# A change to a kernel

A Trainium2 kernel in Tile for eight cores. Each change is traced through the code before it is run; then its result is given, and at the end why.

## The inputs

From the reference program:

~~~python
D_MODEL = 1024
BATCH = 1
SEQ = 512
DEPTH = 2
PLE_DIM = 256
GRID_W = 64
EPS = 1e-6
ROPE_THETA = 10000.0
HA = 4
DH_A = 64
DV_A = 2 * DH_A
WIDTH_A = HA * DV_A
QBLK = 128
CB = 512
CONV_W = 31
HC = 8
DC = 64
WIDTH_C = HC * DC
NA_KR = 8
NA_KC = 16
D_FF = int(math.ceil(8 * D_MODEL / 3 / 256) * 256)
COLS = [
    HA * 2 * DH_A,
    HA * 2 * DH_A,
    WIDTH_A,
    2 * CB,
    WIDTH_C,
    WIDTH_C,
    WIDTH_C,
    3 * D_MODEL,
]
SPLITS = list(np.cumsum(COLS)[:-1].tolist())
D_IN = int(sum(COLS))
kernel_name = "hybrid_diffattn_conformer_natten_block"
_drawn_inputs = setup_float32
def setup_float32(seed: int = 0) -> dict:
    key = jax.random.key(0)
    ks = iter(jax.random.split(key, 32))
    L, D = DEPTH, D_MODEL
    def nrm(shape, scale):
        return jax.random.normal(next(ks), shape, jnp.float32) * scale
    def gain(shape):
        return 1.0 + nrm(shape, 0.02)
    return {
        "x": nrm((BATCH, SEQ, D), 1.0),
        "p": nrm((DEPTH, BATCH, SEQ, PLE_DIM), 1.0),
        "norm_mix": gain((L, D)),
        "w_in": nrm((L, D, D_IN), D ** -0.5),
        "lam_q1": nrm((L, DH_A), 0.1),
        "lam_k1": nrm((L, DH_A), 0.1),
        "lam_q2": nrm((L, DH_A), 0.1),
        "lam_k2": nrm((L, DH_A), 0.1),
        "subln_g": gain((L, DV_A)),
        "conv_w": nrm((L, CONV_W, 1, CB), CONV_W ** -0.5),
        "conv_b": nrm((L, CB), 0.02),
        "cln_g": gain((L, CB)),
        "cln_b": nrm((L, CB), 0.02),
        "rpb": nrm((L, HC, 2 * NA_KR - 1, 2 * NA_KC - 1), 0.02),
        "w_br_a": nrm((L, WIDTH_A, D), WIDTH_A ** -0.5),
        "w_br_b": nrm((L, CB, D), CB ** -0.5),
        "w_br_c": nrm((L, WIDTH_C, D), WIDTH_C ** -0.5),
        "w_o": nrm((L, D, D), D ** -0.5),
        "norm_ffn": gain((L, D)),
        "w_ffn_gate": nrm((L, D, D_FF), D ** -0.5),
        "w_ffn_up": nrm((L, D, D_FF), D ** -0.5),
        "w_ffn_down": nrm((L, D_FF, D), D_FF ** -0.5),
        "norm_ple": gain((L, D)),
        "w_ple_in": nrm((L, PLE_DIM, D), PLE_DIM ** -0.5),
        "w_ple_gate": nrm((L, D, D), D ** -0.5),
        "norm_final": gain((D,)),
    }
def setup_float32(seed=0):
    import zlib
    import numpy as np
    out = dict(_drawn_inputs(seed))
    spreads = {}
    factors = {'norm_mix': 2.743,
     'subln_g': 5.781,
     'conv_b': 3.297,
     'cln_g': 5.805,
     'cln_b': 6.187,
     'rpb': 8.0,
     'norm_ffn': 3.454,
     'norm_ple': 8.0,
     'norm_final': 2.804}
    for name, (base, spread) in spreads.items():
        noise = np.random.default_rng([zlib.crc32(name.encode()), seed]).standard_normal(out[name].shape)
        drawn = base * np.exp(spread * noise) if base else spread * noise
        out[name] = __import__('jax').numpy.asarray(drawn.astype(out[name].dtype))
    for name, factor in factors.items():
        out[name] = (out[name] * factor).astype(out[name].dtype)
    return out
def setup_inputs():
    return {k: jnp.asarray(v).astype(jnp.bfloat16) for k, v in setup_float32(0).items()}
~~~

## The kernel

This version passes the check below. Parts that the changes do not touch are left out, as marked.

~~~python
import math
import numpy as np
import ml_dtypes
import concourse.bass as bass
from concourse import mybir
L, S, D, FF = 2, 512, 1024, 2816
F = 352
EPS = 1e-6
CORES = ("core_a", "core_b", "hbm")
# ... lines 10 to 15 stand in the diff
GROUP = [list(range(8))]
HALF = 256
def input_shard_spec():
    return {
# ... lines 20 to 38 left out
C2 = 0.37524426
def _constants():
    bf = ml_dtypes.bfloat16
    tok = np.arange(S)
# ... lines 43 to 46 left out
    ident = np.eye(128)
    rot = np.zeros((128, 128))
    for m in range(128):
        if m % 64 < 32:
            rot[m + 32, m] = -1.0
# ... lines 52 to 57 left out
    i2 = np.concatenate([np.eye(64), np.eye(64)], 0)
    mask = np.zeros((128, 3, 8, 32))
    for kind, (j, c0) in enumerate(((0, 0), (1, 8), (3, 32))):
        for wi in range(16):
            w = 16 * j + wi
            cs = min(max(w - 8, 0), 48)
# ... lines 64 to 66 left out
    cb = np.concatenate([ident, rot, col, i2, mask.reshape(128, 768)], 1).astype(bf)
# ... lines 68 to 71 left out
    cf = np.concatenate([ident * C2, rot, np.ones((128, 128))], 1).astype(np.float32)
    return cb, hot.astype(bf).reshape(16, 1024), tab, cf
def kernel(tc, ins, outs):
    nc = tc.nc
    cb_np, hot_np, tab_np, cf_np = _constants()
    cb_d = nc.inline_tensor(cb_np, name="cb")
    hot_d = nc.inline_tensor(hot_np, name="hot")
    tab_d = nc.inline_tensor(tab_np, name="tab")
    cf_d = nc.inline_tensor(cf_np, name="cf")
# ... lines 81 to 83 left out
    par = pid % 2
    pools = []
    def pool(name, bufs, space=None):
        cm = tc.sbuf_pool(name=name, bufs=bufs) if space is None else (
            tc.psum_pool(name=name, bufs=bufs) if space == "psum" else
            tc.tile_pool(name=name, bufs=bufs, space=bass.MemoryType.DRAM))
        pools.append(cm)
        return cm.__enter__()
    cst = pool("cst", 1)
    wts = pool("wts", 1)
    rcv = pool("rcv", 1)
    wk = pool("wk", 2)
    ps = pool("ps", 1, "psum")
    dr = pool("dr", 1, "dram")
    def mm(name, shape=None, dt=F32):
        return ps.tile(shape or [128, 512], dt, name=name, tag="mm", bufs=5)
    def tpt(name, shape, dt=BF):
        return ps.tile(shape, dt, name=name, tag="tp", bufs=2)
    def stt(name, shape):
        return ps.tile(shape, F32, name=name, tag="st", bufs=1)
    nc.scalar.preload_act_table_set("exp_and_others")
    xg_ = ins["x"][0].rearrange("(r w) d -> w r d", w=64)
# ... lines 106 to 121 stand in the diff
    loads = []
    NFREE = 27
    def load(out, in_):
        d = nc.sync.dma_start(out=out, in_=in_)
        loads.append(d)
        if len(loads) > NFREE:
            tc.add_manual_dep(d.ins, loads[-3].ins.name, mybir.DependencyInfo(
                mybir.DependencyClass.Sync, mybir.DependencyReason.DATA), reason="loads in flight")
    win, wbra, wbc, wo, wg, wu, wd, wpi, wpg = ([None] * L for _ in range(9))
# ... lines 131 to 133 left out
    PACK = {"a": ("ag", 0), "g": ("ag", 64), "qc": ("qkc", 0), "kc": ("qkc", 64), "vc": ("vv", 0), "v": ("vv", 64)}
    def load_win(l, names):
        w = ins["w_in"][l]
        win[l] = win[l] or {}
        for nm, c0, off, n in SEGS:
            if nm not in names:
                continue
            pk, o = PACK.get(nm, (nm, 0))
            if pk not in win[l]:
                win[l][pk] = wts.tile([128, 8, 192 if pk == "vv" else 128], BF, name=f"w_{pk}{l}", tag=f"w_{pk}")
            t = win[l][pk]
            width = 512 if c0 < 4096 else 1024
            wv = w[:, c0:c0 + width].rearrange("(k p) c -> p k c", p=128)
            for a in range(n // 64):
                b = 8 // (n // 64)
                load(out=t[:, a * b:(a + 1) * b, o:o + n], in_=wv[:, a * b:(a + 1) * b, bass.ds(off, n)])
    MIXSEGS = ("k", "q", "a", "g", "qc", "kc", "vc", "v")
    GATESEGS = ("g0", "g1", "g2")
# ... lines 152 to 161 stand in the diff
        wgu = wts.tile([128, 2, 8, F], BF, name=f"wgu{l}", tag="wgu")
        wg[l] = wgu[:, 0]
        wu[l] = wgu[:, 1]
        for a in range(4):
            for b, nm in enumerate(("w_ffn_gate", "w_ffn_up")):
                load(out=wgu[:, b, 2 * a:2 * a + 2], in_=ins[nm][l].rearrange("(k p) c -> p k c", p=128)[:, 2 * a:2 * a + 2])
        wd[l] = wts.tile([128, 3, D], BF, name=f"wd{l}", tag="wd")
# ... lines 169 to 175 stand in the diff
    def load_p(l):
        t = cst.tile([128, 4, 256], BF, name=f"prow{l}", tag="prow")
        pv = ins["p"][l, 0].rearrange("(r w) d -> w r d", w=64)
        for i in range(4):
            load(out=t[:, i, :], in_=pv[16 * i:16 * i + 16])
# ... lines 181 to 192 stand in the diff
        nc.sync.dma_start(out=tab[:, a], in_=tab_d[:, a, :])
    load_win(0, ("qc", "kc", "vc", "v"))
    cwr = cst.tile([16, L, 128], BF, name="cwr")
    nc.vector.memset(cwr[:], 0.0)
    for l in range(L):
        w = ins["conv_w"][l].rearrange("t a c -> (t a c)")
# ... lines 199 to 202 left out
    g.dma_start(out=pad[:, 16:16 + 465], in_=ins["rpb"][:, 0].rearrange("l a b -> l (a b)"))
    shf = cst.tile([16, L, 15, 48], BF, name="shf")
    for l in range(L):
        pbase = pad[l, :]
        g.dma_start(out=shf[:, l], in_=bass.AP(pbase.tensor, pbase.offset, [[1, 16], [31, 15], [1, 48]]))
    hot = cst.tile([16, 8, 128], BF, name="hot")
    g.dma_start(out=hot[:].rearrange("p a b -> p (a b)"), in_=hot_d[:, :])
    g.dma_start(out=rows[8:9, :], in_=ins["norm_mix"][1:2, bass.ds(pid * 128, 128)])
    g.dma_start(out=rows[9:11, :], in_=ins["norm_ffn"][:, :])
    g.dma_start(out=rows[11:13, :], in_=ins["norm_ple"][:, :])
    g.dma_start(out=rows[13:14, :], in_=ins["norm_final"][:].rearrange("(a b) -> a b", a=1))
    g.dma_start(out=rows[14:16, :], in_=ins["subln_g"][:, :])
    g.dma_start(out=rows[16:18, 0:64], in_=ins["conv_b"][:, :])
    g.dma_start(out=rows[18:20, 0:64], in_=ins["cln_g"][:, :])
    g.dma_start(out=rows[20:22, 0:64], in_=ins["cln_b"][:, :])
    for i, nm in enumerate(("lam_q1", "lam_k1", "lam_q2", "lam_k2")):
        g.dma_start(out=rows[22 + 2 * i:24 + 2 * i, 0:64], in_=ins[nm][:, :])
    load_win(0, GATESEGS)
    load_mid(0)
    load_p(0)
    load_ffn(0)
    def rsqrt_s(v, n, nm, col=False):
        y = wk.tile([128, n], F32, name=f"y_{nm}", tag=f"nwy{n}", bufs=3)
        t = wk.tile([128, n], F32, name=f"t_{nm}", tag=f"nwt{n}", bufs=3)
        nc.vector.tensor_scalar(out=y[:].bitcast(I32), in0=v.bitcast(I32), scalar1=-0.5, scalar2=1597463007.0,
                                op0=ALU.mult, op1=ALU.add)
        if n == 1:
            nc.vector.scalar_tensor_tensor(out=t[:], in0=y[:], scalar=v, in1=y[:], op0=ALU.mult, op1=ALU.mult)
        else:
# ... lines 232 to 241 stand in the diff
    nc.vector.tensor_copy(vec0[:], vp[:])
    ssl = cst.tile([128, 4], F32, name="ssl")
    def row_square(i):
        jk = wk.tile([128, D], BF, name="jk", tag="dee")
        nc.scalar.activation(jk[:], xrow[:, i, :], ACTF.Square, accum_out=ssl[:, i:i + 1])
# ... lines 247 to 260 stand in the diff
    rs0 = rsqrt_s(ssl[:], 4, "x0")
    def bcast(rs, i0, nm):
        bp = stt("bp", [128, HALF])
        for i in range(2):
            nc.tensor.matmul(bp[:, 128 * i:128 * i + 128], lhsT=rs[:, i0 + i:i0 + i + 1].to_broadcast([128, 128]),
                             rhs=identf, start=True, stop=True)
        rb = wk.tile([128, HALF], F32, name="rb_" + nm, tag="rb", bufs=5)
        nc.scalar.copy(rb[:], bp[:])
        return rb
    xres = cst.tile([128, S], F32, name="xres")
    def setup_res():
        xp = tpt("xp", [128, S])
        for i in range(4):
            nc.tensor.transpose(xp[:, 128 * i:128 * i + 128], xrow[:, i, bass.ds(pid * 128, 128)], ident)
        nc.scalar.copy(xres[:], xp[:])
    zp = cst.tile([128, 544], BF, name="zp")
    nc.vector.memset(zp[:], 0.0)
    an = []
    for j in range(4):
        wdt = 256 if j in (0, 3) else 384
        t = cst.tile([128, wdt], BF, name=f"an{j}")
        if wdt == 384:
            nc.gpsimd.memset(t[:], 0.0)
        an.append(t)
    vec = cst.tile([128, 32], F32, name="vec")
    nlam = cst.tile([128, 2], F32, name="nlam")
    subg = cst.tile([128, 2], F32, name="subg")
    gfin = cst.tile([128, 1], F32, name="gfin")
    hgb = cst.tile([64, 4], F32, name="hgb")
    def setup_small():
# ... lines 291 to 297 stand in the diff
        nc.tensor.matmul(lp[:], lhsT=onesf[0:64, :], rhs=prod[:], start=True, stop=True)
        le = cst.tile([128, 4], F32, name="le")
        nc.scalar.activation(le[:], lp[:], ACTF.Exp)
        nc.vector.tensor_tensor(out=nlam[:], in0=le[:, 2:4], in1=le[:, 0:2], op=ALU.subtract)
        nc.vector.tensor_scalar(out=gfin[:], in0=vec[:, 13:14], scalar1=C2, scalar2=None, op0=ALU.mult)
        nc.vector.tensor_scalar(out=hgb[:], in0=vec[0:64, 18:22], scalar1=0.5, scalar2=None, op0=ALU.mult)
        for l in range(L):
            li = 0.8 - 0.6 * math.exp(-0.3 * l)
            nc.vector.tensor_scalar(out=nlam[:, l:l + 1], in0=nlam[:, l:l + 1], scalar1=-li, scalar2=None, op0=ALU.add)
            nc.vector.tensor_scalar(out=subg[:, l:l + 1], in0=vec[:, 14 + l:15 + l], scalar1=(1.0 - li) * C2, scalar2=None, op0=ALU.mult)
    cdiag, bm = [None] * L, [None] * L
    def setup_mixers(l):
        cp = tpt("cp", [128, 16])
        nc.tensor.transpose(cp[:], cwr[:, l, :], ident[0:16, 0:16])
        cw = cst.tile([128, 16], BF, name=f"cw{l}")
        nc.vector.tensor_copy(cw[:], cp[:])
        dg = cst.tile([128, 16, 64], BF, name=f"dg{l}")
        nc.gpsimd.tensor_tensor(out=dg[:], in0=i2.unsqueeze(1).to_broadcast([128, 16, 64]),
                                in1=cw[:].unsqueeze(2).to_broadcast([128, 16, 64]), op=ALU.mult)
        cdiag[l] = dg
        bp = mm("bt", [128, 8, 48])
        for r in range(8):
            nc.tensor.matmul(bp[:], lhsT=hot[:, r, :], rhs=shf[:, l, r:r + 8, :], start=(r == 0), stop=(r == 7))
        t = cst.tile([128, 3, 8, 32], BF, name=f"bm{l}")
        for kind, o in enumerate((16, 8, 0)):
            nc.vector.tensor_tensor(out=t[:, kind], in0=bp[:, :, o:o + 32], in1=mask[:, kind], op=ALU.add)
        bm[l] = t
    pin = [None] * L
    def ple_in(l):
        pT = wk.tile([128, 2, S], BF, name="pT", tag="dee")
        for k in range(2):
            tp = mm("ptp", [128, S], BF)
            for i in range(4):
                nc.tensor.transpose(tp[:, 128 * i:128 * i + 128], prow[l][:, i, 128 * k:128 * k + 128], ident)
            nc.scalar.copy(pT[:, k, :], tp[:])
        pp = mm("pp")
        for k in range(2):
            nc.tensor.matmul(pp[:], lhsT=wpi[l][:, k, :], rhs=pT[:, k, :], start=(k == 0), stop=(k == 1))
# ... lines 336 to 350 stand in the diff
    cc = coll.__enter__()
    def gather(key, src, pat="R p f -> S p R f", how="repeat", dst=None):
        dst = R[key][:] if dst is None else dst
        sem = cc.sems[semof[key]]
        inc = cc.remote_dma_broadcast_einops(dst, src, remote_sem=sem, **{how: pat})
        cc.wait_inc(sem, inc, acquire=[dst])
    def hs(h):
        return slice(HALF * h, HALF * h + HALF)
    def sigm(out, t, v):
        nc.vector.scalar_tensor_tensor(out=out, in0=t, scalar=1.0, in1=v, op0=ALU.add, op1=ALU.mult)
    def send_main(key, l, h, gvec):
        xgb = wk.tile([128, HALF], BF, name="xgb", tag="xgb")
        nc.vector.tensor_scalar(out=xgb[:], in0=xres[:, hs(h)], scalar1=gvec, scalar2=None, op0=ALU.mult)
        gather((key, l, h), xgb[:])
    def send_stats(key, l, h):
        sq = wk.tile([128, HALF], BF, name="sq", tag="sq")
        nc.scalar.activation(sq[:], xres[:, hs(h)], ACTF.Square)
        sp = stt("sp", [128, 2])
        for i in range(2):
            nc.tensor.matmul(sp[:, i:i + 1], lhsT=sq[:, 128 * i:128 * i + 128], rhs=onecol, start=True, stop=True)
# ... lines 371 to 379 stand in the diff
        if anchor is not None:
            after(red, anchor)
        return rsqrt_s(v[:], 2, key)
# ... lines 383 to 415 stand in the diff
            else:
                self.RS[h] = rs0[:, 2 * h:2 * h + 2]
                self.RB[h] = bcast(rs0, 2 * h, "x0")
# ... lines 419 to 431 stand in the diff
            nc.vector.tensor_tensor(out=t2[:], in0=rp[:], in1=sinv, op=ALU.mult)
            nc.vector.tensor_tensor(out=dst, in0=t1[:], in1=t2[:], op=ALU.add)
        def krot(self, h):
            self.rope(self.kb[h], HALF, tab[:, 0, hs(h)], tab[:, 1, hs(h)], self.kr[:, hs(h)])
        def qrot(self, h):
# ... lines 437 to 443 stand in the diff
            nc.scalar.activation(sg[:], tn[64:128, :], ACTF.Tanh, scale=0.5)
            zf = wk.tile([64, HALF], BF, name="zf", tag="zf")
            sigm(zf[:], sg[:], tn[0:64, :])
            for dup in range(2):
                zv = zp[64 * dup:64 * dup + 64, 15 - dup:15 - dup + 512].rearrange(
                    "p (r w) -> p w r", w=64)[:, 32 * h:32 * h + 32, :]
                zs_ = zf[:].rearrange("p (w r) -> p w r", r=8)
                if dup == 0:
                    nc.vector.tensor_copy(zv, zs_)
# ... lines 453 to 459 stand in the diff
            nc.vector.tensor_tensor(out=self.qk[:, 1, hs(h)], in0=t[64:128, :], in1=rb[64:128, :], op=ALU.mult)
        def v(self, h, i):
            t = mm("vp_", [128, 192])
# ... lines 463 to 475 stand in the diff
            l = self.l
            cvp = mm("cvp", [64, S])
            for i in range(16):
                nc.tensor.matmul(cvp[:], lhsT=cdiag[l][:, i, :], rhs=zp[:, 2 * i:2 * i + S], start=(i == 0), stop=(i == 15))
            self.z2 = z2 = wk.tile([64, S], F32, name="z2", tag="z2", bufs=1)
            self.zs = zs = wk.tile([128, S], BF, name="zs", tag="zs", bufs=1)
            nc.scalar.activation(z2[:].rearrange("p (w r) -> p w r", r=8), cvp[:].rearrange("p (r w) -> p w r", w=64),
                                 ACTF.Identity, bias=vec[0:64, 16 + l:17 + l], scale=0.5)
            nc.vector.tensor_copy(zs[0:64, :], z2[:])
            nc.scalar.activation(zs[64:128, :], z2[:], ACTF.Square)
        def cstat(self):
            sp = stt("csp", [128, 4, 2])
            for i in range(4):
                nc.tensor.matmul(sp[:, i, :], lhsT=self.zs[:, 128 * i:128 * i + 128], rhs=sel2, start=True, stop=True)
            sv = wk.tile([128, 4, 2], F32, name="csv", tag="csv", bufs=1)
# ... lines 491 to 497 stand in the diff
            after(red, anchor)
            cv = wk.tile([128, 4], F32, name="cv", tag="cv", bufs=1)
            nc.vector.tensor_tensor(out=cv[:], in0=ct[:, 0, :], in1=ct[:, 0, :], op=ALU.mult)
            nc.vector.tensor_tensor(out=cv[:], in0=ct[:, 1, :], in1=cv[:], op=ALU.subtract)
# ... lines 502 to 508 stand in the diff
            for a in range(2):
                for i in range(2):
                    nc.tensor.matmul(rp_[:, a, 128 * i:128 * i + 128],
                                     lhsT=self.cyb[:, a, 2 * h + i:2 * h + i + 1].to_broadcast([128, 64]),
                                     rhs=identf, start=True, stop=True)
# ... lines 514 to 522 stand in the diff
                self.ys[h] = wk.tile([128, 384], BF, name="ysend", tag="ysend")
            return self.ys[h]
        def nscore(self, h):
            l, qk = self.l, self.qk
            sp_ = mm("nsp", [128, 2, 256])
            c0s = (0, 8, 24, 32)
            for jj in range(2):
                j = 2 * h + jj
                kind = (0, 1, 1, 2)[j]
                nc.tensor.matmul(sp_[:, jj, :], lhsT=ident, rhs=bm[l][:, kind].rearrange("p r c -> p c r"),
                                 start=True, stop=False)
                last = nc.tensor.matmul(sp_[:, jj, :], lhsT=qk[:, 0, 128 * j:128 * j + 128],
                                 rhs=qk[:, 1, 8 * c0s[j]:8 * c0s[j] + 256], start=False, stop=True)
            nm = wk.tile([128, 2], F32, name="nm", tag="nm")
            nc.vector.tensor_reduce(out=nm[:], in_=sp_[:], axis=AX.X, op=ALU.max, negate=True)
            sm = wk.tile([128, 2], F32, name="sm", tag="sm")
            ee = wk.tile([128, 2, 256], BF, name="ee", tag="ee")
            for jj in range(2):
                nc.scalar.activation(ee[:, jj, :], sp_[:, jj, :], ACTF.Exp, bias=nm[:, jj:jj + 1],
# ... lines 542 to 551 left out
        def nT(self, j):
            ch = self.CH[j]
            tp = tpt("ntp", [128, len(ch), 128])
            for a in range(len(ch)):
                nc.tensor.transpose(tp[:, a, :], an[j][:, 128 * a:128 * a + 128], ident)
            self.nn[j] = at = wk.tile([128, 3, 128], BF, name="nat", tag="nat")
            nc.vector.tensor_copy(at[:, 0:len(ch), :], tp[:])
        def nAV(self, j):
            ch = self.CH[j]
            if j % 2 == 0:
                self.yo = mm("yo", [64, HALF])
            for a, c in enumerate(ch):
                nc.tensor.matmul(self.yo[:, 128 * (j % 2):128 * (j % 2) + 128], lhsT=self.vv[:, c, 0:64],
# ... lines 565 to 567 left out
        def dscore(self, h):
            sm = wk.tile([128, 2], F32, name="dsm", tag="dsm")
            nm = wk.tile([128, 2], F32, name="dnm", tag="dnm")
            ee = wk.tile([128, 2, 512], BF, name="dee", tag="dee")
            for c in range(2):
# ... lines 573 to 579 stand in the diff
            nc.vector.reciprocal(r1[:], sm[:, 1:2])
            nc.vector.scalar_tensor_tensor(out=r1[:], in0=r1[:], scalar=sm[:, 0:1], in1=nlam[:, self.l:self.l + 1],
                                           op0=ALU.mult, op1=ALU.mult)
            dg = wk.tile([128, 128], BF, name="ddg", tag="ddg")
            nc.vector.tensor_scalar(out=dg[:], in0=ident, scalar1=r1[:], scalar2=None, op0=ALU.mult)
            nc.vector.scalar_tensor_tensor(out=s0[:, 0:1], in0=sm[:, 0:1], scalar=EPS, in1=sm[:, 0:1], op0=ALU.mult, op1=ALU.mult)
            self.dd[h] = (ee, dg, s0)
        def dT(self, h):
            ee, dg, s0 = self.dd[h]
            tp = tpt("dtp", [128, 4, 128], F32)
            for a in range(4):
                ks = slice(128 * a, 128 * a + 128)
                nc.tensor.matmul(tp[:, a, :], lhsT=ee[:, 0, ks], rhs=ident, start=True, stop=False)
                i = nc.tensor.matmul(tp[:, a, :], lhsT=ee[:, 1, ks], rhs=dg[:], start=False, stop=True)
            at = wk.tile([128, 4, 128], BF, name="dat", tag="dat")
            nc.scalar.copy(at[:], tp[:])
            self.dd[h] = (at, s0)
            return i
        def dAV(self, h):
            op = mm("dop", [128, 128])
            for a in range(4):
                i = nc.tensor.matmul(op[:], lhsT=self.dd[h][0][:, a, :], rhs=self.vv[:, a, 64:192], start=(a == 0), stop=(a == 3))
            sq = wk.tile([128, 128], BF, name="dsq", tag="dsq")
            vs = wk.tile([128, 1], F32, name="dvs", tag="dvs")
            nc.scalar.activation(sq[:], op[:], ACTF.Square, accum_out=vs[:])
# ... lines 605 to 611 stand in the diff
            tp2 = tpt("dtp2", [128, 128])
            nc.tensor.transpose(tp2[:], self.dd[h][:], ident)
            nc.scalar.activation(self.ysend(h)[:, 0:128], tp2[:], ACTF.Copy, scale=subg[:, self.l:self.l + 1])
        def send_y(self, h):
            gather(("y", self.l, h), self.ysend(h)[:])
        def branches(self, h, mid=None):
            l, yr = self.l, R["y", self.l, h]
            pa = mm("pa", [128, HALF])
# ... lines 620 to 622 left out
            pb = mm("pb", [128, HALF])
            for k in range(8):
                nc.tensor.matmul(pb[:], lhsT=wbc[l][0:64, k, :], rhs=yr[0:64, k, 128:384], start=(k == 0), stop=(k == 7))
            if mid:
                mid()
            pc = mm("pc", [128, HALF])
            for k in range(8):
                nc.tensor.matmul(pc[:], lhsT=wbc[l][64:128, k, :], rhs=yr[64:128, k, 128:384], start=(k == 0), stop=(k == 7))
            us = []
            for b, pt in enumerate((pa, pb, pc)):
                u = wk.tile([128, HALF], F32, name=f"u{b}", tag="f1", bufs=9)
                sigm(u[:], self.tg[h][:, b, :], pt[:])
                us.append(u)
                if b == 1:
                    nc.vector.tensor_tensor(out=us[0][:], in0=us[0][:], in1=us[1][:], op=ALU.add)
            ms = wk.tile([128, HALF], BF, name="ms", tag="ms")
            nc.vector.tensor_tensor(out=ms[:], in0=us[0][:], in1=us[2][:], op=ALU.add)
            gather(("m", l, h), ms[:])
        def wo(self, h):
            l = self.l
            t = mm("wop", [128, HALF])
            for k in range(8):
                nc.tensor.matmul(t[:], lhsT=wo[l][:, k, :], rhs=R["m", l, h][:, k, :], start=(k == 0), stop=(k == 7))
            nc.vector.scalar_tensor_tensor(out=xres[:, hs(h)], in0=t[:], scalar=0.5, in1=xres[:, hs(h)],
                                           op0=ALU.mult, op1=ALU.add)
            send_main("x2", l, h, vec[:, 9 + l:10 + l])
        def gu(self, h, i):
# ... lines 650 to 665 left out
            th = wk.tile([128, HALF], F32, name="fth", tag="f1", bufs=9)
# ... lines 667 to 669 left out
        def down(self, h, q):
            l = self.l
            if q == 0:
                self.ds = wk.tile([128, 8, HALF], BF, name="dsend", tag="big")
# ... lines 674 to 680 left out
            if q % 2 == 0:
                nc.scalar.copy(self.ds[:, 2 * q:2 * q + 2, :], pd[:])
            else:
                nc.vector.tensor_copy(self.ds[:, 2 * q:2 * q + 2, :], pd[:])
            if q == 3:
                gather(("d", l, h), self.ds[:], "R p S f -> S p R f", "rearrange")
        def x3(self, h):
            l = self.l
            t = mm("dsum", [128, HALF])
            for k in range(8):
                nc.tensor.matmul(t[:], lhsT=ident, rhs=R["d", l, h][:, k, :], start=(k == 0), stop=(k == 7))
            dx = wk.tile([128, HALF], F32, name="dx", tag="f1", bufs=9)
            nc.vector.tensor_tensor(out=dx[:], in0=t[:], in1=self.frs[h][:], op=ALU.mult)
            nc.vector.scalar_tensor_tensor(out=xres[:, hs(h)], in0=dx[:], scalar=0.5, in1=xres[:, hs(h)],
                                           op0=ALU.mult, op1=ALU.add)
            send_main("x3", l, h, vec[:, 11 + l:12 + l])
        def ple(self, h):
            l = self.l
            t = mm("pgp", [128, HALF])
            for k in range(8):
                m = nc.tensor.matmul(t[:], lhsT=wpg[l][:, k, :], rhs=R["x3", l, h][:, k, :], start=(k == 0), stop=(k == 7))
                if k == 0:
                    rs = rstd_rows("x3", l, h, m)
            rb = bcast(rs, 0, "x3")
            th = wk.tile([128, HALF], F32, name="pth", tag="f1", bufs=9)
            nc.vector.tensor_tensor(out=th[:], in0=t[:], in1=rb[:], op=ALU.mult)
            nc.scalar.activation(th[:], th[:], ACTF.Tanh, scale=0.5)
            sigm(th[:], th[:], pin[l][:, hs(h)])
            nc.vector.tensor_tensor(out=xres[:, hs(h)], in0=xres[:, hs(h)], in1=th[:], op=ALU.add)
            if l + 1 < L:
# ... lines 711 to 735 stand in the diff
    a.krot(0)
    a.ag(0)
    a.qrot(0)
    a.qkc(0)
# ... lines 740 to 743 left out
    for l in range(L):
        a.k(1)
        a.ag(1)
        a.krot(1)
        a.q(1)
# ... lines 749 to 756 stand in the diff
            load_win(1, MIXSEGS)
        anchor = a.nscore(0)
        if l == 0:
            a.gate(0, 0)
            setup_res()
        a.crows(anchor)
        a.dT(0)
# ... lines 764 to 789 left out
        if l == 0:
            load_win(1, GATESEGS)
            load_p(1)
            load_mid(1)
        a.wo(0)
        a.branches(1, lambda: send_stats("x2", l, 0))
# ... lines 796 to 812 left out
        else:
            a.gu(1, 2)
            a.x3(0)
            a.down(1, 0)
            send_stats("x3", l, 0)
# ... lines 818 to 822 left out
        if l + 1 < L:
            send_stats("x4", l, 0)
        a.down(1, 3)
        if l + 1 < L:
            load_ffn(l + 1)
# ... lines 828 to 831 left out
            b.ag(0)
            b.krot(0)
            a.x3(1)
            b.q(0)
            b.qkc(0)
            send_stats("x3", l, 1)
# ... lines 838 to 841 left out
            a.ple(1)
            b.gate(0, 1)
            b.gate(0, 2)
            send_stats("x4", l, 1)
# ... lines 846 to 854 stand in the diff
    order.__exit__(None, None, None)
    coll.__exit__(None, None, None)
    for cm in reversed(pools):
        cm.__exit__(None, None, None)
~~~

## The check

Each version is built for the chip and then run in the instruction-level simulator with its race detector on. The run must end, and the outputs must be finite and agree with the reference within bounds. A version can fail by a data race, a semaphore race, a deadlock, NaN or inf, wrong values, a read of memory that it has not written, or a refusal by the build. The simulator fills memory that was never written with NaN and refuses most reads of bytes that still belong to an earlier tile. Tile gives a tile its slot at its first write; tiles of one tag take their slots in the order in which the code first writes them, while other ready work may be reordered; a deadlock over slots is found when the kernel is built.

## Change 1, to the kernel above

~~~diff
--- before.py
+++ after.py
@@ -10,6 +10,7 @@
 BF = mybir.dt.bfloat16
 I32 = mybir.dt.int32
 F32 = mybir.dt.float32
+FR = mybir.dt.float32r
 ACTF = mybir.ActivationFunctionType
 ALU = mybir.AluOpType
 AX = mybir.AxisListType
@@ -106,16 +107,11 @@
     xrow = wts.tile([128, 4, D], BF, name="xrow", tag="wd")
     rows0 = cst.tile([8, 128], BF, name="rows0")
     nc.scalar.dma_start(out=rows0[:], in_=ins["norm_mix"][0].rearrange("(k p) -> k p", p=128))
+    idt = cst.tile([128, 128], BF, name="idt")
+    nc.sync.dma_start(out=idt[:], in_=cb_d[:, 0:128])
+    ident = idt[:]
     for i in range(4):
         (nc.sync if i % 2 == 0 else nc.scalar).dma_start(out=xrow[:, i, :], in_=xg_[16 * i:16 * i + 16])
-    cb = cst.tile([128, cb_np.shape[1]], BF, name="cbt")
-    nc.scalar.dma_start(out=cb[:], in_=cb_d[:, :])
-    ident = cb[:, 0:128]
-    rot = cb[:, 128:256]
-    onecol = cb[:, 256:257]
-    sel2 = cb[:, 258:260]
-    i2 = cb[:, 260:324]
-    mask = cb[:, 324:324 + 768].rearrange("p (t r c) -> p t r c", t=3, r=8)
     rows = cst.tile([32, 128], BF, name="rows")
     nc.gpsimd.memset(rows[:], 0.0)
     g = nc.gpsimd
@@ -152,10 +148,10 @@
     def load_mid(l):
         wbra[l] = wts.tile([128, 4, 128], BF, name=f"wbra{l}")
         load(out=wbra[l][:], in_=ins["w_br_a"][l].rearrange("(k p) c -> p k c", p=128))
-        wbc[l] = wts.tile([128, 8, 128], BF, name=f"wbc{l}")
+        wbc[l] = wts.tile([128, 8, 128], BF, name=f"wbc{l}", tag=f"wbc{l}")
         load(out=wbc[l][0:64], in_=ins["w_br_b"][l].rearrange("(k p) c -> p k c", p=64))
         load(out=wbc[l][64:128], in_=ins["w_br_c"][l].rearrange("(k p) c -> p k c", p=64))
-        wo[l] = wts.tile([128, 8, 128], BF, name=f"wo{l}")
+        wo[l] = wts.tile([128, 8, 128], BF, name=f"wo{l}", tag=f"wo{l}")
         for a in range(2):
             load(out=wo[l][:, 4 * a:4 * a + 4], in_=ins["w_o"][l].rearrange("(k p) c -> p k c", p=128)[:, 4 * a:4 * a + 4])
     def load_ffn(l):
@@ -169,7 +165,7 @@
         for a in range(2):
             load(out=wd[l][:, a, :], in_=ins["w_ffn_down"][l][128 * a:128 * a + 128, :])
         load(out=wd[l][0:96, 2, :], in_=ins["w_ffn_down"][l][256:352, :])
-        wpg[l] = wts.tile([128, 8, 128], BF, name=f"wpg{l}")
+        wpg[l] = wts.tile([128, 8, 128], BF, name=f"wpg{l}", tag=f"wpg{l}")
         for a in range(2):
             load(out=wpg[l][:, 4 * a:4 * a + 4], in_=ins["w_ple_gate"][l].rearrange("(k p) c -> p k c", p=128)[:, 4 * a:4 * a + 4])
     prow = {}
@@ -181,12 +177,19 @@
         prow[l] = t
         wpi[l] = wts.tile([128, 2, 128], BF, name=f"wpi{l}")
         load(out=wpi[l][:], in_=ins["w_ple_in"][l].rearrange("(k p) c -> p k c", p=128))
-    cf = cst.tile([128, 384], F32, name="cft")
-    load_win(0, ("k", "q"))
-    nc.sync.dma_start(out=cf[:], in_=cf_d[:, :])
-    identf = cf[:, 0:128]
-    rotf = cf[:, 128:256]
-    onesf = cf[:, 256:384]
+    cfr = cst.tile([128, 384], FR, name="cft")
+    load_win(0, ("k",))
+    cb = cst.tile([128, cb_np.shape[1] - 128], BF, name="cbt")
+    nc.sync.dma_start(out=cb[:], in_=cb_d[:, 128:])
+    onecol = cb[:, 128:129]
+    sel2 = cb[:, 130:132]
+    i2 = cb[:, 132:196]
+    mask = cb[:, 196:196 + 768].rearrange("p (t r c) -> p t r c", t=3, r=8)
+    load_win(0, ("q",))
+    nc.sync.dma_start(out=cfr[:].bitcast(F32), in_=cf_d[:, :])
+    identf = cfr[:, 0:128]
+    rotf = cfr[:, 128:256]
+    onesf = cfr[:, 256:384]
     load_win(0, ("a", "g"))
     tab = cst.tile([128, 2, S], F32, name="tabt")
     for a in range(2):
@@ -232,10 +235,26 @@
             nc.vector.tensor_tensor(out=t[:], in0=y[:], in1=y[:], op=ALU.mult)
             nc.vector.tensor_tensor(out=t[:], in0=t[:], in1=v, op=ALU.mult)
         nc.vector.scalar_tensor_tensor(out=t[:], in0=t[:], scalar=-3.33538471, in1=t[:], op0=ALU.add, op1=ALU.mult)
-        nc.vector.scalar_tensor_tensor(out=y[:], in0=t[:], scalar=5.00031777, in1=y[:], op0=ALU.add, op1=ALU.mult)
-        return y
+        r = wk.tile([128, n], FR, name=f"r_{nm}", tag=f"nwr{n}", bufs=4)
+        nc.vector.scalar_tensor_tensor(out=r[:], in0=t[:], scalar=5.00031777, in1=y[:], op0=ALU.add, op1=ALU.mult)
+        return r
     order = tc.manual_schedule(engines={mybir.EngineType.PE})
     order.__enter__()
+    B = {("cs", 0): rcv.tile([128, 8, 8], F32, name="r_cs")}
+    for h in range(2):
+        B["y", h] = rcv.tile([128, 8, 384], BF, name=f"r_y{h}")
+        B["m", h] = rcv.tile([128, 8, HALF], BF, name=f"r_m{h}")
+        B["d", h] = rcv.tile([128, 8, HALF], BF, name=f"r_d{h}")
+        for st in ("x2", "x3", "x4"):
+            B[st, h] = rcv.tile([128, 8, HALF], BF, name=f"r_{st}{h}")
+            B[st + "s", h] = rcv.tile([128, 8, 2], F32, name=f"r_{st}s{h}")
+    keys = list(B)
+    def after(ins, anchor):
+        tc.add_manual_dep(ins.ins, anchor.ins.name, mybir.DependencyInfo(
+            mybir.DependencyClass.Sync, mybir.DependencyReason.DATA), reason="not before the data is due")
+    def behind(ins, earlier):
+        tc.add_manual_dep(ins.ins, earlier.ins.name, mybir.DependencyInfo(
+            mybir.DependencyClass.NoSync, mybir.DependencyReason.DATA), reason="issue order")
     vp = tpt("vp0", [128, 8])
     nc.tensor.transpose(vp[:], rows0[:], ident[0:8, 0:8])
     vec0 = cst.tile([128, 8], F32, name="vec0")
@@ -247,14 +266,24 @@
     row_square(0)
     row_square(1)
     hi = wk.tile([128, 8, S], BF, name="hi", tag="big")
-    lo = wk.tile([128, 8, S], BF, name="lo", tag="big")
+    xa = wts.tile([128, 5, S], FR, name="xa", tag="wgu")
+    xb = wk.tile([128, 3, S], FR, name="xb", tag="big")
+    xf = []
     for k in range(8):
         tp = mm("xt", [128, S], BF)
         for i in range(4):
             nc.tensor.transpose(tp[:, 128 * i:128 * i + 128], xrow[:, i, 128 * k:128 * k + 128], ident)
         nc.scalar.activation(hi[:, k, :], tp[:], ACTF.Copy, scale=vec0[:, k:k + 1])
-        nc.vector.scalar_tensor_tensor(out=lo[:, k, :], in0=tp[:], scalar=vec0[:, k:k + 1], in1=hi[:, k, :],
-                                       op0=ALU.mult, op1=ALU.subtract)
+        xk = xa[:, k, :] if k < 5 else xb[:, k - 5, :]
+        cut = nc.vector.tensor_scalar(out=xk, in0=tp[:], scalar1=vec0[:, k:k + 1], scalar2=None, op0=ALU.mult)
+        xf.append(xk)
+    wf = {}
+    for nm, tags in (("k", ("wo1", "wbc1")), ("q", ("wpg1", "pin"))):
+        wf[nm] = []
+        for i, tg in enumerate(tags):
+            t = (cst if tg == "pin" else wts).tile([128, 4, 128], FR, name=f"wf_{nm}{i}", tag=tg)
+            behind(nc.vector.tensor_copy(t[:], win[0][nm][:, 4 * i:4 * i + 4, :]), cut)
+            wf[nm] += [t[:, j, :] for j in range(4)]
     row_square(2)
     row_square(3)
     nc.vector.tensor_scalar(out=ssl[:], in0=ssl[:], scalar1=1.0 / D, scalar2=EPS, op0=ALU.mult, op1=ALU.add)
@@ -291,7 +320,7 @@
         vp = tpt("vp", [128, 32])
         nc.tensor.transpose(vp[:], rows[:], ident[0:32, 0:32])
         nc.vector.tensor_copy(vec[:], vp[:])
-        prod = cst.tile([64, 4], F32, name="prod")
+        prod = cst.tile([64, 4], FR, name="prod")
         nc.vector.tensor_tensor(out=prod[:, 0:2], in0=vec[0:64, 22:24], in1=vec[0:64, 24:26], op=ALU.mult)
         nc.vector.tensor_tensor(out=prod[:, 2:4], in0=vec[0:64, 26:28], in1=vec[0:64, 28:30], op=ALU.mult)
         lp = stt("lp", [128, 4])
@@ -336,15 +365,6 @@
         t = cst.tile([128, S], F32, name=f"pin{l}", tag="pin")
         nc.scalar.mul(t[:], pp[:], 0.5)
         pin[l] = t
-    B = {("cs", 0): rcv.tile([128, 8, 8], F32, name="r_cs")}
-    for h in range(2):
-        B["y", h] = rcv.tile([128, 8, 384], BF, name=f"r_y{h}")
-        B["m", h] = rcv.tile([128, 8, HALF], BF, name=f"r_m{h}")
-        B["d", h] = rcv.tile([128, 8, HALF], BF, name=f"r_d{h}")
-        for st in ("x2", "x3", "x4"):
-            B[st, h] = rcv.tile([128, 8, HALF], BF, name=f"r_{st}{h}")
-            B[st + "s", h] = rcv.tile([128, 8, 2], F32, name=f"r_{st}s{h}")
-    keys = list(B)
     semof = {(k[0], l, k[1]): i + l * len(keys) for l in range(L) for i, k in enumerate(keys)}
     R = {(k[0], l, k[1]): B[k] for l in range(L) for k in keys}
     coll = tc.collective(replica_groups=GROUP, shared_outs=[B[k][:] for k in keys], sems=len(semof))
@@ -371,9 +391,6 @@
         sv = wk.tile([128, 2], F32, name="sv", tag="sv")
         nc.vector.tensor_scalar(out=sv[:], in0=sp[:], scalar1=EPS / 8, scalar2=None, op0=ALU.add)
         gather((key + "s", l, h), sv[:])
-    def after(ins, anchor):
-        tc.add_manual_dep(ins.ins, anchor.ins.name, mybir.DependencyInfo(
-            mybir.DependencyClass.Sync, mybir.DependencyReason.DATA), reason="not before the data is due")
     def rstd_rows(key, l, h, anchor=None):
         v = wk.tile([128, 2], F32, name="vst", tag="vst")
         red = nc.vector.tensor_reduce(out=v[:], in_=R[key + "s", l, h][:].rearrange("p r f -> p f r"), axis=AX.X, op=ALU.add)
@@ -383,33 +400,34 @@
     class Layer:
         def __init__(self, l):
             self.l = l
-            FD = F32 if l == 0 else BF
+            FD = FR
             self.FD = FD
-            self.qk = wk.tile([64, 2, S], BF, name="qk", tag="qk", bufs=1)
+            self.qk = wk.tile([64, 2, S], FR, name="qk", tag="qk", bufs=1)
             self.kr = wk.tile([128, S], FD, name=f"kr{l}", tag="kr", bufs=1)
             self.qr = wk.tile([128, 2, 128], FD, name=f"qr{l}", tag="qr", bufs=1)
             self.vv = wk.tile([128, 4, 192], BF, name="vv", tag="vv", bufs=1)
             if l == 0:
                 self.hT = [hi[:, :, hs(h)] for h in range(2)]
-                self.hL = [lo[:, :, hs(h)] for h in range(2)]
             else:
                 self.hT = [R["x4", l - 1, h] for h in range(2)]
             self.RB, self.RS = [None] * 2, [None] * 2
             self.tg, self.ys, self.kb, self.qb, self.frs = ([None] * 2 for _ in range(5))
             self.dd, self.nn = {}, {}
-        def proj(self, wt, h, nm, sl=slice(None), n=HALF, both=False):
-            t = mm(nm, [128, n])
-            parts = [self.hT[h]] + ([self.hL[h]] if both and self.l == 0 else [])
-            for a, ht in enumerate(parts):
-                for k in range(8):
-                    i = nc.tensor.matmul(t[:], lhsT=wt[:, k, :], rhs=ht[:, k, sl], start=(a == 0 and k == 0),
-                                         stop=(a == len(parts) - 1 and k == 7))
-                    if a == 0 and k == 0:
-                        self.first = i
+        def proj(self, nm, h, sl=None, n=HALF):
+            t = mm(nm + "p", [128, n])
+            o = HALF * h if self.l == 0 else 0
+            cols = bass.ds(par * 128 + o, 128) if sl else slice(o, o + HALF)
+            exact = self.l == 0 and nm in wf
+            wt = wf[nm] if exact else win[self.l][nm]
+            for k in range(8):
+                rhs = xf[k][:, cols] if exact else hi[:, k, cols] if self.l == 0 else self.hT[h][:, k, cols]
+                i = nc.tensor.matmul(t[:], lhsT=wt[k] if exact else wt[:, k, :], rhs=rhs, start=(k == 0), stop=(k == 7))
+                if k == 0:
+                    self.first = i
             return t
         def k(self, h):
             l = self.l
-            t = self.proj(win[l]["k"], h, "kp", both=True)
+            t = self.proj("k", h)
             if l > 0:
                 self.RS[h] = rstd_rows("x4", l - 1, h, self.first)[:]
                 self.RB[h] = bcast(self.RS[h], 0, "x4")
@@ -419,13 +437,13 @@
             self.kb[h] = kb = wk.tile([128, HALF], self.FD, name=f"kb{l}", tag="kb")
             nc.vector.tensor_tensor(out=kb[:], in0=t[:], in1=self.RB[h][:], op=ALU.mult)
         def q(self, h):
-            t = self.proj(win[self.l]["q"], h, "qp", bass.ds(par * 128, 128), 128, both=True)
+            t = self.proj("q", h, True, 128)
             self.qb[h] = qb = wk.tile([128, 128], self.FD, name=f"qb{self.l}", tag="qb")
             nc.vector.scalar_tensor_tensor(out=qb[:], in0=t[:], scalar=0.125, in1=self.RB[h][:, bass.ds(par * 128, 128)],
                                            op0=ALU.mult, op1=ALU.mult)
         def rope(self, kb, n, cosv, sinv, dst):
             rp = mm("ropeps", [128, n])
-            nc.tensor.matmul(rp[:], lhsT=rotf if self.l == 0 else rot, rhs=kb[:], start=True, stop=True)
+            nc.tensor.matmul(rp[:], lhsT=rotf, rhs=kb[:], start=True, stop=True)
             t1 = wk.tile([128, n], F32, name="t1", tag="f1", bufs=9)
             nc.vector.tensor_tensor(out=t1[:], in0=kb[:], in1=cosv, op=ALU.mult)
             t2 = wk.tile([128, n], F32, name="t2", tag="f1", bufs=9)
@@ -437,7 +455,7 @@
             o = bass.ds(par * 128 + HALF * h, 128)
             self.rope(self.qb[h], 128, tab[:, 0, o], tab[:, 1, o], self.qr[:, h, :])
         def ag(self, h):
-            t = self.proj(win[self.l]["ag"], h, "agp")
+            t = self.proj("ag", h)
             tn = wk.tile([128, HALF], F32, name="tn", tag="f1", bufs=9)
             nc.vector.tensor_tensor(out=tn[:], in0=t[:], in1=self.RB[h][:], op=ALU.mult)
             sg = wk.tile([64, HALF], F32, name="sg", tag="f1", bufs=9)
@@ -453,7 +471,7 @@
                 else:
                     nc.scalar.copy(zv, zs_)
         def qkc(self, h):
-            t = self.proj(win[self.l]["qkc"], h, "qkc")
+            t = self.proj("qkc", h)
             rb = self.RB[h]
             nc.vector.scalar_tensor_tensor(out=self.qk[:, 0, hs(h)], in0=t[0:64, :], scalar=0.125, in1=rb[0:64, :],
                                            op0=ALU.mult, op1=ALU.mult)
@@ -463,13 +481,13 @@
             for k in range(8):
                 nc.tensor.matmul(t[:], lhsT=self.hT[h][:, k, 128 * i:128 * i + 128], rhs=win[self.l]["vv"][:, k, :],
                                  start=(k == 0), stop=(k == 7))
-            nc.vector.tensor_scalar(out=self.vv[:, 2 * h + i, :], in0=t[:], scalar1=self.RS[h][:, i:i + 1], scalar2=C2,
+            nc.vector.tensor_scalar(out=self.vv[:, 2 * h + i, :], in0=t[:], scalar1=self.RS[h][:, i:i + 1].bitcast(F32), scalar2=C2,
                                     op0=ALU.mult, op1=ALU.mult)
         def gate(self, h, b):
             if b == 0:
                 self.tg[h] = wk.tile([128, 3, HALF], F32, name="tg", tag="tg")
             tg = self.tg[h]
-            t = self.proj(win[self.l][f"g{b}"], h, "gp")
+            t = self.proj(f"g{b}", h)
             nc.vector.tensor_tensor(out=tg[:, b, :], in0=t[:], in1=self.RB[h][:], op=ALU.mult)
             nc.scalar.activation(tg[:, b, :], tg[:, b, :], ACTF.Tanh, scale=0.5)
         def conv(self):
@@ -491,7 +509,7 @@
             nc.vector.tensor_copy(sv[:], sp[:])
             gather(("cs", self.l, 0), sv[:].rearrange("p a b -> p (a b)"))
         def crows(self, anchor):
-            self.cyb = cyb = wk.tile([128, 2, 4], F32, name="cyb", tag="cyb", bufs=1)
+            self.cyb = cyb = wk.tile([128, 2, 4], FR, name="cyb", tag="cyb", bufs=1)
             ct = wk.tile([128, 2, 4], F32, name="ct", tag="ct", bufs=1)
             red = nc.vector.tensor_reduce(out=ct[:], in_=R["cs", self.l, 0][:].rearrange("p r (i a) -> p a i r", a=2),
                                           axis=AX.X, op=ALU.add)
@@ -502,7 +520,7 @@
             nc.vector.tensor_scalar(out=cv[:], in0=cv[:], scalar1=0.0, scalar2=EPS, op0=ALU.max, op1=ALU.add)
             cy = rsqrt_s(cv[:], 4, "cv")
             nc.vector.tensor_copy(cyb[:, 0, :], cy[:])
-            nc.vector.tensor_tensor(out=cyb[:, 1, :], in0=cy[:], in1=ct[:, 0, :], op=ALU.mult)
+            self.rows_done = nc.vector.tensor_tensor(out=cyb[:, 1, :], in0=cy[:], in1=ct[:, 0, :], op=ALU.mult)
         def ctail(self, h):
             l = self.l
             rp_ = mm("crs", [64, 2, HALF])
@@ -514,9 +532,10 @@
             zc = wk.tile([64, HALF], F32, name="zc", tag="f1", bufs=9)
             nc.vector.tensor_tensor(out=zc[:], in0=self.z2[:, hs(h)], in1=rp_[:, 0, :], op=ALU.mult)
             nc.vector.tensor_tensor(out=zc[:], in0=zc[:], in1=rp_[:, 1, :], op=ALU.subtract)
-            nc.scalar.activation(zc[:], zc[:], ACTF.Identity, bias=hgb[:, 2 + l:3 + l], scale=hgb[:, l:l + 1])
             th = wk.tile([64, HALF], F32, name="th", tag="f1", bufs=9)
-            nc.scalar.activation(th[:], zc[:], ACTF.Tanh)
+            nc.scalar.activation(th[:], zc[:], ACTF.Tanh, bias=hgb[:, 2 + l:3 + l], scale=hgb[:, l:l + 1])
+            nc.vector.tensor_scalar(out=zc[:], in0=zc[:], scalar1=hgb[:, l:l + 1], scalar2=hgb[:, 2 + l:3 + l],
+                                    op0=ALU.mult, op1=ALU.add)
             sigm(self.ysend(h)[0:64, 128:384], th[:], zc[:])
         def ysend(self, h):
             if self.ys[h] is None:
@@ -573,7 +592,9 @@
                 sp_ = mm("dsp")
                 nc.tensor.matmul(sp_[:], lhsT=self.qr[64 * c:64 * c + 64, h, :], rhs=self.kr[64 * c:64 * c + 64, :],
                                  start=True, stop=True)
-                nc.vector.tensor_reduce(out=nm[:, c:c + 1], in_=sp_[:], axis=AX.X, op=ALU.max, negate=True)
+                red = nc.vector.tensor_reduce(out=nm[:, c:c + 1], in_=sp_[:], axis=AX.X, op=ALU.max, negate=True)
+                if h == 1:
+                    behind(red, self.rows_done)
                 nc.scalar.activation(ee[:, c, :], sp_[:], ACTF.Exp, bias=nm[:, c:c + 1], accum_out=sm[:, c:c + 1])
             s0 = wk.tile([128, 2], F32, name="ds0", tag="ds0")
             r1 = wk.tile([128, 1], F32, name="dr1", tag="dr1")
@@ -605,7 +626,7 @@
             nc.vector.scalar_tensor_tensor(out=vs[:], in0=vs[:], scalar=1.0 / 128, in1=self.dd[h][1][:, 0:1], op0=ALU.mult, op1=ALU.add)
             rd = rsqrt_s(vs[:], 1, "dr")
             on = wk.tile([128, 128], BF, name="on", tag="on")
-            nc.vector.tensor_scalar(out=on[:], in0=op[:], scalar1=rd[:], scalar2=None, op0=ALU.mult)
+            nc.vector.tensor_scalar(out=on[:], in0=op[:], scalar1=rd[:].bitcast(F32), scalar2=None, op0=ALU.mult)
             self.dd[h] = on
             return i
         def dT2(self, h):
@@ -711,25 +732,29 @@
                 send_main("x4", l, h, vec[:, 8:9])
         def final(self, h):
             l = self.l
-            send_stats("x4", l, h)
             xgb = wk.tile([128, HALF], BF, name="xgf", tag="xgb")
             nc.vector.tensor_scalar(out=xgb[:], in0=xres[:, hs(h)], scalar1=gfin[:], scalar2=None, op0=ALU.mult)
-            self.tp = mm("ftp", [128, 2, 128], BF)
+            tp = mm("ftp", [128, 2, 128], BF)
             for i in range(2):
-                m = nc.tensor.transpose(self.tp[:, i, :], xgb[:, 128 * i:128 * i + 128], ident)
-        def final2(self, h, anchor=None):
-            l = self.l
-            rr = rstd_rows("x4", l, h, anchor)
+                nc.tensor.transpose(tp[:, i, :], xgb[:, 128 * i:128 * i + 128], ident)
+            send_stats("x4", l, h)
             fo = wk.tile([128, 2, 128], BF, name="fo", tag="fo")
-            nc.vector.tensor_scalar(out=fo[:, 0, :], in0=self.tp[:, 0, :], scalar1=rr[:, 0:1], scalar2=None, op0=ALU.mult)
-            nc.scalar.activation(fo[:, 1, :], self.tp[:, 1, :], ACTF.Copy, scale=rr[:, 1:2])
+            nc.vector.tensor_copy(fo[:], tp[:])
             fr = R["x4", l, h][:].rearrange("p k f -> p (k f)").rearrange("p (i k c) -> p i k c", i=2, k=8)
             gather(("x4", l, h), fo[:], "R p i c -> S p i R c", dst=fr)
+            self.fr = fr
+        def final2(self, h):
+            rr = rstd_rows("x4", self.l, h)
+            fr = self.fr.rearrange("p i k c -> p i (k c)")
             ov = outs[0][0].rearrange("(r w) d -> w r d", w=64)
-            fr = fr.rearrange("p i k c -> p i (k c)")
             for i in range(2):
+                fn = wk.tile([128, D], BF, name="fn", tag="dee")
+                if i == 0:
+                    nc.vector.tensor_scalar(out=fn[:], in0=fr[:, i, :], scalar1=rr[:, i:i + 1].bitcast(F32), scalar2=None, op0=ALU.mult)
+                else:
+                    nc.scalar.activation(fn[:], fr[:, i, :], ACTF.Copy, scale=rr[:, i:i + 1].bitcast(F32))
                 b = 32 * h + 16 * i
-                (nc.sync if i == 0 else nc.scalar).dma_start(out=ov[b:b + 16], in_=fr[:, i, :])
+                (nc.sync if i == 0 else nc.scalar).dma_start(out=ov[b:b + 16], in_=fn[:])
     a = Layer(0)
     a.k(0)
     a.q(0)
@@ -749,8 +774,8 @@
         a.conv()
         a.qrot(1)
         a.qkc(1)
+        a.cstat()
         a.dscore(0)
-        a.cstat()
         a.v(1, 0)
         a.v(1, 1)
         if l == 0:
@@ -846,9 +871,9 @@
             a = b
         else:
             a.final(0)
-            a.final2(0)
             a.x3(1)
             send_stats("x3", l, 1)
+            a.final2(0)
             a.ple(1)
             a.final(1)
             a.final2(1)
~~~

### Trace

1. The hunks in order.
 - Alias `FR` (float32r).
 - `cb` split: `idt` loads columns 0:128 on sync, `cb` holds 128: with re-based indices.
 - Tags `wbc{l}`, `wo{l}`, `wpg{l}` written out (pool `wts`).
 - `cf` becomes `cfr` in FR, loaded through a float32 bitcast; `load_win(0, ("k","q"))` is split.
 - `rsqrt_s` returns a new FR tile `r`, tag `nwr{n}`, 4 slots. `B`, `keys`, `after` move up and `behind` is added.
 - `lo` goes. `xa` [128,5,512] FR takes tag `wgu`, `xb` [128,3,512] FR takes tag `big`. Copies `wf` of the k and q weights take tags `wo1`, `wbc1`, `wpg1`, `pin`.
 - `prod`, `kr`, `qr`, `kb`, `qb`, `qk`, `cyb` become FR; `proj` is rewritten with `exact`.
 - `ctail` folds its affine into Tanh; `dscore` gets `behind`; `cstat` moves before `dscore(0)`.
 - `final`/`final2` gather the transposed rows first and scale after; `final2(0)` moves later.

2. Constant slices. Old columns 256, 258:260, 260:324, 324: minus the 128 removed give 128, 130:132, 132:196, 196:, which are the new indices. `rot` in bf16 has no reader left: `rope` now uses `rotf`. `ident` comes from `idt`, loaded before the first transpose. Closed.

3. Operand kinds. `rotf`, `kb` are both FR; `qr`, `kr` both FR; `wf` and `xf` both FR; `rs`, `identf` both FR; `prod`, `onesf` both FR. In `nscore` the bias matmul is bf16 by bf16, and `qk[:,0]` by `qk[:,1]` is FR by FR, into one fp32 bank with the start on the first of the pair. `rs` as a scalar is bitcast to F32 in `v`, `dAV`, `final2`. No mixed pair is found.

4. `rsqrt_s`: `y` and `t` are written as before, and `r` is written from `t` and `y`. Could `r` be overwritten while `rs0` is in use? `rs0` has n=4, tag `nwr4`, and the next n=4 users are the `crows` calls, one per layer. With 4 slots, three tiles at most occupy the tag. Closed.

5. Tags of `wf`. Sizes: 4*128*4 = 2048 bytes, equal to `wo1`, `wbc1`, `wpg1` (8*128*2 = 2048) and `pin` (512*4 = 2048). Is each tag first written by `wf`? `load_mid(1)` comes inside the loop after `load_win(1, GATESEGS)`, and `load_ffn(1)` after `a.down(1, 3)`, so in code order `wf` is first and the later tile waits for the q and k matmuls of layer 0, which precede it on the in-order PE. For `pin`, the call of `ple_in(0)` stands in left-out lines, so nothing is concluded from it.

6. Tag `big`, 2 slots of pool `wk`: `hi` takes one (8*512*2 = 8192 bytes), `xb` the other (3*512*4 = 6144). The next tiles are `dsend`, written in `down`, after the last layer-0 reader of `hi` (projections, gates). No circular wait follows from the printed order.

7. Tag `wgu`, pool `wts`, declared `pool("wts", 1)`: one slot. Size: `wgu` is 2*8*352*2 = 11264 bytes, `xa` 5*512*4 = 10240, so it fits. Which is first written in code order? The definition is `wgu = wts.tile([128, 2, 8, F], BF, name=f"wgu{l}", tag="wgu")`, followed by `load(out=wgu[:, b, 2 * a:2 * a + 2], ...)` for a in 0..3, b in 0..1. The call `load_ffn(0)` stands directly before `def rsqrt_s`, after `load_p(0)`. The diff's hunks leave that stretch alone: one ends at the `tab` loads, the next starts inside `rsqrt_s`. The first write of `xa` is `tensor_scalar(out=xk, ...)` at k=0, well after `order.__enter__()`.

8. So the order of first writes for the tag is `wgu0`, `xa`, `wgu1`. Does `wgu0` get released before `xa` is needed? Its readers are `wg[0]` and `wu[0]`, in `gu` of layer 0, called with h 0 and 1 inside the loop. Thus `xa` may be written only after the last layer-0 `gu`.

9. What does that `gu` need? The readers of `xa`: `proj` with `exact`, `xk = xa[:, k, :] if k < 5`, so `a.k(0)` trip k=0 reads `xf[0]`, in `xa`; trip 4 reads `xa[:,4]`; trips 5 to 7 read `xb`. `a.k(0)` comes first after `a = Layer(0)`, on a PE held to program order by `manual_schedule`. The gate/up matmuls of layer 0 come after `branches` and `wo` on the same engine; also by data, `gu` uses the gathered x2 from `wo`, which needs `dAV`, `dscore`, `kr`, `kb`, `k(0)`. Chain: write of `xa` waits for release of `wgu0`; the release waits for `gu`; `gu` waits for `k(0)`; `k(0)` waits for `xa`. A cycle.

10. Can the scheduler let `xa` go first? Tiles of one tag get their slots in the code's order of writes, and the loads of `wgu0` have no input from `xa`; the kernel's own throttle on them is the `loads[-3]` dependence on earlier loads. `xrow` shows the contrasting arrangement: it shares tag `wd`, but its loads stand before `load_ffn(0)`, so `wd0` waits for `xrow`, not the reverse. For `wgu` the order is inverted. The cycle is not opened by any printed line.

11. Remaining places.
 - `behind(..., cut)`: both are VectorE instructions, copy after cut in code, consistent.
 - `behind(red, self.rows_done)` for h == 1 needs `crows` traced before `dscore(1)`; that call is in left-out lines.
 - `ctail`: Tanh of scale*zc + bias reads `zc` before the VectorE overwrite; Tile orders that write after the read. Same values as before.
 - `final`: `fo` is unscaled, the gather lands in the buffer of `("x4", l, h)`, and `final2` multiplies by `rr[:, i:i+1]` per token row; token i*128+p lies on partition p, so the scale matches.
 - `fn` uses tag `dee`: 1024*2 = 2048 bytes, as `ee` (2*512*2).

12. Weighing. The tag cycle of steps 7 to 10 is certain on every schedule, since it rests on slot order and a true data chain, and it shows while the kernel is being built, ahead of any numerics. Nothing else printed fails, and the operand check found no refusal to precede it. Forecast: the build will report a deadlock over the `wgu` slot.

Verdict before the run: it deadlocks (chance of passing: 4 in 100).

### Result

The version deadlocked.

~~~text
concourse.bass_interp.DeadlockException: Deadlock detected!
Tile xt_287 (needed by I-288, InstMatmult from kernel.py::275) is waiting for a slot of tag 'mm' of pool 'ps' (bufs=5); all of that tag's slots are held by xt_252, xt_259, xt_266, xt_273, xt_280.
Tile xa_250 (needed by I-258, InstTensorScalarPtr from kernel.py::278) is waiting for a slot of tag 'wgu' of pool 'wts' (bufs=1); all of that tag's slots are held by wgu0_203.
Tile wd0_212 (needed by I-213, InstDMACopy from kernel.py::121) is waiting for a slot of tag 'wd' of pool 'wts' (bufs=1); all of that tag's slots are held by xrow_119.
If the tiles on a line above must be live at the same time, raise bufs= for their tag or give some of them another tag.
Core 0, ins I-215, InstDMACopy from kernel.py::121 deadlocked waiting for instruction I-213, InstDMACopy from kernel.py::121 to complete in instruction I-215
Core 0, ins I-217, InstDMACopy from kernel.py::121 deadlocked waiting for instruction I-214, InstDMACopy from kernel.py::121 to complete in instruction I-217
Core 0, ins I-289, InstMatmult from kernel.py::275 deadlocked waiting for instruction I-288, InstMatmult from kernel.py::275 to start in instruction I-289
Core 0, ins I-290, InstMatmult from kernel.py::275 deadlocked waiting for instruction I-289, InstMatmult from kernel.py::275 to start in instruction I-290
Core 0, ins I-292, InstActivation from kernel.py::276 deadlocked waiting for instruction I-289, InstMatmult from concourse/kernel
~~~

## Trying a fix

Steps 7 to 9 found it: `xa_250` waits for the one `wgu` slot, held by `wgu0_203`; with `xt` holding all five `mm` slots, `xt_287` stalls too. The repair must write `xa` before `wgu0`, so `load_ffn(0)` has to follow the `xf` writes.

~~~diff
--- before.py
+++ after.py
@@ -224,5 +224,4 @@
     load_mid(0)
     load_p(0)
-    load_ffn(0)
     def rsqrt_s(v, n, nm, col=False):
         y = wk.tile([128, n], F32, name=f"y_{nm}", tag=f"nwy{n}", bufs=3)
@@ -285,4 +284,5 @@
             behind(nc.vector.tensor_copy(t[:], win[0][nm][:, 4 * i:4 * i + 4, :]), cut)
             wf[nm] += [t[:, j, :] for j in range(4)]
+    load_ffn(0)
     row_square(2)
     row_square(3)
~~~

Now `xa` takes the `wgu` slot first and frees it after the layer-0 k and q matmuls; `wgu0` then loads, well before `gu`. No printed load stands between the two places, so the `loads[-3]` chain keeps its order, and tile sizes do not change. The risk left is the `pin` tag, whose `ple_in(0)` call is not printed, and float32r operands or numerics that the deadlock hid. They weigh less than the closed cycle. Chance of passing: 80 in 100.

The patched version passed the check.

The patched version passed, which settles the try's open risks, the `pin` tag and the float32r operands, for the check; it was not run on a chip. Moving `load_ffn(0)` cures the fault and adds no order beyond sharing `wgu`. Layer 0's gate and up weights can now load only once `xa` is released, and the loads traced after them follow through the `loads[-3]` chain. The try's "The repair must write `xa` before `wgu0`" is too strong: a separate free tag for `xa`, space permitting, would also break the cycle.

## Why change 1 failed

The rule, from the stated slot order of Tile and borne out by the runs: tiles of one tag get slots in the order of their first writes, and if all the tag's slots are held, a later tile waits until an earlier one is released. In the earlier kernel `load_ffn(0)` stood in the same place; what protected it was that `lo` took tag `big`, so in the printed code only `wgu0` and, later, `wgu1` asked for `wgu`. Change 1 asks for that one slot for `xa` after `wgu0` has taken it, and `gu`, which releases `wgu0`, can run only after the transposes and projections that need `xa` written.

On a chip. The build stops while the instructions are being ordered, so no program exists and nothing reaches a chip.

The trace in hindsight. Steps 7 to 9 decided it. The recounted sizes agree: 11264 and 10240 bytes for `wgu` and `xa`, 2048 for the `wf` tags, 8192 and 6144 in `big`. Step 9's chain through `k(0)` is sound, although the build stalls even before it, at the sixth `xt` tile.

Step 8's reading of `wgu0` in `gu` rests on left-out lines, as do step 5's silence on `pin` and step 11's doubt about `rows_done`. The patched version keeps those `pin` and `behind` lines, so its pass settles both doubts for the check. The trace named no second fault, and the pass shows none.

To carry over. When a new tile borrows a tag, find every tile of that tag and the order of their first writes in the code. If all the tag's slots, here one, are held by earlier tiles that are released only by work that needs the new tile, the build will deadlock.
